# A change to a kernel

A Trainium2 kernel in raw Bass. Each change is traced through the code before it is run; then its result is given, and at the end why.

## The inputs

From the reference program:

~~~python
D_MODEL = 1024
BATCH = 1
SEQ = 512
DEPTH = 2
CTX_LEN = 256
GRID_W = 64
RWKV_HEAD_DIM = 64
RWKV_DIM = D_MODEL
RWKV_HEADS = RWKV_DIM // RWKV_HEAD_DIM
DECAY_LORA = 64
ICLR_LORA = 64
GATE_LORA = 128
CONV_DIM = D_MODEL // 2
CONV_WIDTH = 31
SGU_DIM = D_MODEL // 2
SGU_GROUPS = 8
CHUNK = 128
D_FF = ((8 * D_MODEL // 3 + 255) // 256) * 256
N_BRANCH = 3
NORM_EPS = 1e-6
LN_EPS = 1e-5
GN_EPS = 64e-5
OFF_R = 0
OFF_K = OFF_R + RWKV_DIM
OFF_V = OFF_K + RWKV_DIM
OFF_WF = OFF_V + RWKV_DIM
OFF_WB = OFF_WF + DECAY_LORA
OFF_AF = OFF_WB + DECAY_LORA
OFF_AB = OFF_AF + ICLR_LORA
OFF_G = OFF_AB + ICLR_LORA
RWKV_COLS = OFF_G + GATE_LORA
OFF_CONV = RWKV_COLS
OFF_SGU = OFF_CONV + 2 * CONV_DIM
OFF_GATE = OFF_SGU + 2 * SGU_DIM
P_IN = OFF_GATE + N_BRANCH * D_MODEL
kernel_name = "hybrid_rwkv7_conformer_sgu_prefix_dit"
~~~

The reference program's inputs, by name, type and shape:

~~~text
x: float32 [1, 512, 1024]
c: float32 [1, 1024]
ctx: float32 [1, 256, 1024]
c_ctx: float32 [1024]
w_mod: float32 [2, 1024, 6144]
b_mod: float32 [2, 6144]
norm1_g: float32 [2, 1024]
norm2_g: float32 [2, 1024]
w_in: float32 [2, 1024, 8576]
rwkv_shift: float32 [2, 3, 3456]
rwkv_w0: float32 [2, 2, 1024]
rwkv_w_up: float32 [2, 2, 64, 1024]
rwkv_a0: float32 [2, 2, 1024]
rwkv_a_up: float32 [2, 2, 64, 1024]
rwkv_g_up: float32 [2, 128, 1024]
rwkv_k_k: float32 [2, 1024]
rwkv_k_a: float32 [2, 1024]
rwkv_r_k: float32 [2, 1024]
rwkv_gn_g: float32 [2, 1024]
rwkv_gn_b: float32 [2, 1024]
rwkv_out: float32 [2, 1024, 1024]
conv_dw: float32 [2, 31, 512]
conv_dw_b: float32 [2, 512]
conv_ln_g: float32 [2, 512]
conv_ln_b: float32 [2, 512]
conv_out: float32 [2, 512, 1024]
sgu_ln_g: float32 [2, 512]
sgu_ln_b: float32 [2, 512]
sgu_w: float32 [2, 8, 128, 128]
sgu_b: float32 [2, 8, 128]
sgu_out: float32 [2, 512, 1024]
w_merge: float32 [2, 1024, 1024]
ffn_w_in: float32 [2, 1024, 5632]
ffn_w_out: float32 [2, 2816, 1024]
final_norm_g: float32 [1024]
~~~

## The kernel

This version passes the check below. Parts that the changes do not touch are left out, as marked.

~~~python
import itertools
from contextlib import ExitStack
import numpy as np
import concourse.bass as bass
from concourse import mybir
ALU = mybir.AluOpType
ACT = mybir.ActivationFunctionType
F32 = mybir.dt.float32
P = 128
D = 1024
DEPTH = 2
CTX = 256
LAT = 512
T = CTX + LAT
GRID_W = 64
KT = D // P
HD = 64
C = 64
NCH = T // C
# ... lines 20 to 25 left out
DFF = ((8 * D // 3 + 255) // 256) * 256
FT = DFF // P
# ... lines 28 to 35 left out
BW = 8 * P
# ... lines 37 to 40 left out
H = C // 2
# ... lines 42 to 58 left out
H0, LW, LA, LG = 0, 8, 9, 10
# ... lines 60 to 62 left out
SA, SW, BK = 16, 18, 20
KR = 24
PB, BKT, UV = 32, 40, 44
XT_, X_, T_ = 48, 49, 50
# ... lines 67 to 76 left out
YA0, X0 = 44, 36
CU, VTK, M0 = (12, 13, 15, 18), (14, 16, 17, 19), (55, 52, 53, 54, 14, 16, 17, 19)
CY, SU, SV = 24, 28, 32
H1, SGW, SGB, MTMP = 20, 52, 54, 22
# ... lines 81 to 86 stand in the diff
ACT0 = 12
class Steps:
    def __init__(self, sem, names, turns=1):
        self.sem, self.names, self.turns = sem, list(names), turns
        self.index = {n: i for i, n in enumerate(self.names)}
        assert len(self.index) == len(self.names)
        self.k = 0
    def at(self, name, turn=0):
        return self.sem, turn * len(self.names) + self.index[name] + 1
    def mark(self, name):
        assert self.names[self.k] == name, (self.names[self.k], name)
        self.k = (self.k + 1) % len(self.names)
        return self.sem, 1
# ... lines 100 to 102 left out
    return dict(PE=["w", "a", "g", "pad"],
                A=["raw0", "raw1", "raw2", "act0", "act2"],
                V=[f"s{n}{x}" for n in range(3) for x in "abc"])
# ... lines 106 to 108 left out
UP_ORDER = ((0, 0), (1, 1), (1, 0), (0, 1))
NLEV = 4
GRP = 4
# ... lines 112 to 165 left out
    def at(self, g, j=0):
        return self.sem, g * self.per + j + 1
# ... lines 168 to 173 left out
EXP, SIGMOID, LOG, GELU, SILU = 0, 2, 5, 11, 18
NORMS = {("norm1", 0): 0, ("norm2", 0): 1, ("norm1", 1): 2, ("norm2", 1): 3, ("final", 1): 4}
# ... lines 176 to 237 left out
    return dict(PE=list(GELU_EARLY) + [n for n in whole_flow(l) if n[0] != "t" or n[1] == "r"], A=a, V=v, G=SUMS + [n.replace("p", "m") for n in parts_of_merge() if n[1] != "0"])
# ... lines 239 to 241 left out
SUMS = [f"{x}{j}" for x in ("sa", "sq", "ya", "yq") for j in range(1, CT)]
LAST_TURN_TAPS = ((18, 0), (15, 15))
def names_out(per):
    return dict(PE=[f"o{h}{j}{n}" for h in range(2) for j in range(KT) for n in range(per)],
                V=[f"x{h}{j}" for h in range(2) for j in range(KT)])
# ... lines 247 to 252 stand in the diff
        pe += [f"p{n}.{j}" for n in PRODUCTS]
        a += [f"{x}{j}" for x in ("c", "sb", "s")]
        v += [f"{x}.{j}" for x in COMBINED] + [f"a{j}"]
        g += [f"w{n}.{j}" for n in (1, 2, 3, 4)]
    return dict(PE=pe, A=a, V=v, G=g)
# ... lines 258 to 260 left out
def build(nc, x_in, c_in, w_stream, ups_in, par_in, const_in, scanmask_in, sgu_w_in, sgu_b_in, out):
# ... lines 262 to 264 left out
    with ExitStack() as st:
        def sem(name):
            return st.enter_context(nc.semaphore(name))
        arena = st.enter_context(nc.sbuf_tensor("arena", [P, NSLOT * T], F32))
        ring = st.enter_context(nc.sbuf_tensor("ring", [P, 4 * BW], F32))
# ... lines 270 to 272 left out
        mod = st.enter_context(nc.sbuf_tensor("mod", [P, 48 * 2], F32))
        a_mod = st.enter_context(nc.sbuf_tensor("a_mod", [P, 2 * 2 * KT], F32))
        psum = st.enter_context(nc.psum_tensor("psum", [P, 4, 1024], F32))
        w_in = [sem(f"weights_in_{i}") for i in range(4)]
# ... lines 277 to 313 left out
        phases = {}
        def phase(key, names, turns=1, chunks=()):
            ph = {e: Steps(sem(f"{key}_{e}"), ns, turns) for e, ns in names.items() if ns}
# ... lines 317 to 323 stand in the diff
            phase(f"branch{l}", names_branch(l), 1, flow_chunks(l))
# ... lines 325 to 333 stand in the diff
        early, eg, eu = event("early_projected", 2 * len(EARLY)), event("early_gate", 4), event("early_product", 4)
        order = ["mod"]
        for l in range(DEPTH):
            order += [f"lora{l}", f"pairs{l}", f"branch{l}", f"res1{l}", f"ffn{l}", f"res2{l}"]
# ... lines 338 to 342 left out
        chunk_base, n = {}, 0
        for key in order:
# ... lines 345 to 352 left out
        def settle(eng):
            eng.sem_inc(s_settled, 1)
        def slot(n, a=0, b=T):
            return arena[:, n * T + a:n * T + b]
        def by_chunk(ap, c0=0):
# ... lines 358 to 423 left out
        def bank(b, rows=slice(0, P), a=0, z=512):
            return psum[rows, b // 2, b % 2 * 512 + a:b % 2 * 512 + z]
# ... lines 426 to 440 left out
        def cols(l):
            return 0 if l < DEPTH - 1 else CTX
        AFTER = (("norm1", 1), ("final", 1))
        NORM_FROM = {("norm2", 0): cols(0), ("norm1", 1): 0, ("norm2", 1): cols(1), ("final", 1): cols(1)}
# ... lines 445 to 455 left out
        def segs(a, b):
            return [(s, max(a, lo), min(b, hi)) for s, lo, hi in ((0, 0, CTX), (1, CTX, T)) if max(a, lo) < min(b, hi)]
# ... lines 458 to 460 left out
        def side_cols(c0, h):
            return ((c0, CUT), (CUT, T))[h]
        def project_two(eng, tiles, chunks, rhs, c0, ready):
            lhs = [chunk_blocks(n) for n in chunks]
            last = [None, None]
# ... lines 466 to 483 left out
        def arrived(eng, key, q):
            eng.wait_ge(w_in[q % 4], 16 * (chunk_base[key] // 4 + q // 4 + 1))
        def column_half(l, h):
            m = (T - cols(l)) // 2
            return cols(l) + h * m, cols(l) + (h + 1) * m
# ... lines 489 to 495 left out
        def w_sum(j, n):
            k = WSUM * T + (4 * (j % 2) + n - 1) * 4 * P
            return arena[:, k:k + 4 * P]
# ... lines 499 to 504 stand in the diff
        cond = arena[:, COND:COND + KT * 32].rearrange("p (k m) -> p k m", m=32)
        sgu_w = arena[:, SGW * T:SGW * T + GROUPS * P]
        sgu_b = arena[:, SGB * T:SGB * T + CT * P]
        block = st.enter_context(nc.Block())
        @block.sync
        def _(sp):
            last = {}
            def pair_loads(l):
                base = chunk_base[f"pairs{l}"]
                used = (zk, zr, zv)
                def chunk(n):
                    if n >= 4:
                        sp.wait_ge(*used[(n - 4) % 3].at(KT * l + (n - 4) // 3, 1))
                    elif n in last:
                        sp.wait_ge(*last[n])
# ... lines 520 to 537 left out
            def loads(key, names, freed):
                for q, name in enumerate(names):
                    if q % 4 in last:
                        sp.wait_ge(*last[q % 4])
                    load_chunk(sp, chunk_base[key] + q)
                    last[q % 4] = freed(name)
            first = phases["mod"]["PE"]
            for q in range(0, MOD_ITEMS, 2):
                if q >= 4:
                    sp.wait_ge(*first.at(f"m0.{q - 4}"))
# ... lines 548 to 550 left out
            for l in range(DEPTH):
                S = phases["lora"]["PE"]
                loads(f"lora{l}", lora_chunks, lambda name: S.at(name, l))
                pair_loads(l)
# ... lines 555 to 568 stand in the diff
            freed = {}
            def take(tile, reader):
                if freed.get(tile):
                    pe.wait_ge(*freed[tile])
                freed[tile] = reader
            def mod_item(m, q, n, S, name, key):
# ... lines 575 to 582 left out
                mm.then_inc(*S.mark(name))
            def mod_turn(m):
# ... lines 585 to 588 left out
                for j in range(4):
                    mm = pe.matmul(result[:, :, j, :], lhsT=slot(MODT, j * P, j * P + P), rhs=pick,
                                   start=True, stop=True, skip_group_check=True)
# ... lines 592 to 598 stand in the diff
                S = phases["mod"]["PE"]
                pe.wait_ge(*silu.at(0))
                for q in range(MOD_ITEMS):
                    mod_item(0, q, q, S, f"m0.{q}", "mod")
# ... lines 603 to 608 left out
            def lora_phase(l):
                n = NORMS["norm1", l]
                key, S = f"lora{l}", phases["lora"]["PE"]
# ... lines 612 to 623 left out
            def pair_phase(l):
# ... lines 625 to 644 left out
                def gelu_tiles():
                    S = phases[f"branch{l}"]["PE"]
# ... lines 647 to 773 left out
                def product(g, j):
                    d, first = j // 3, 4 * (j % 3)
                    pr = 2 + 2 * (j % 2)
                    for c in range(first, first + 4):
                        right = kr_tiles(g)[:, :, c, d]
                        at, n = (c - first) * P, (P if c * C >= y0 else C)
                        for h in range(2):
                            mm = mm64(bank(pr + h, a=at, z=at + n), bk_chunk(d, c, head(h)), right[head(h), 0:n // C], True, True)
                    mm.then_inc(pg.sem, 1)
# ... lines 783 to 994 left out
                        weave(("PE", l, t), s=dense(t), d=gelu_tiles())
                    else:
                        weave(("PE", l, t), d=dense(t))
            def branch_phase(l):
# ... lines 999 to 1057 left out
                for name in merge_flow(l):
# ... lines 1059 to 1069 left out
                    else:
# ... lines 1071 to 1081 left out
                        mov = (ya_, cv, sg)[b] if name[0] == "p" else hs
# ... lines 1083 to 1085 left out
            def out_phase(which, l, mov, per, ready, norm):
                c0 = cols(l)
                ph = phases[which]
                S, V = ph["PE"], ph["V"]
                for i in range(2 * KT):
                    h, j = divmod(i, KT)
                    tile = i % 3
                    a, b = side_cols(c0, h)
                    take(tile, V.at(f"x{h}{j}", l))
                    for n in range(per):
                        arrived(pe, f"{which}{l}", per * i + n)
                        for k, w in zip(range(8 * n, len(mov)), chunk_blocks(per * i + n)):
                            if i == 0:
                                pe.wait_ge(*ready(k))
                            mm = pe.matmul(psum[:, tile, a - c0:b - c0], lhsT=w, rhs=mov[k][:, a:b],
                                           start=(k == 0), stop=(k == len(mov) - 1), skip_group_check=True)
                        mm.then_inc(*S.mark(f"o{h}{j}{n}"))
                    if i == 1:
                        take(3, nr.at(NORMS[norm], 1))
# ... lines 1105 to 1110 stand in the diff
                c0, n = cols(l), NORMS["norm2", l]
                for i in range(2):
                    take(i, (A.at("s0", l), V.at("a0", l))[i])
                    arrived(pe, f"ffn{l}", i)
                for x, mm in zip("gu", project_two(pe, (0, 1), (0, 1), hs, c0, lambda k: hh.at(n, k))):
                    mm.then_inc(*S.mark(f"{x}0"))
                m = (T - c0) // 2
                G = ph["G"]
                for j in range(1, FT):
# ... lines 1120 to 1124 left out
                    for i in PRODUCTS:
                        left = {1: ring_half(2 * j, 0), 2: ring_half(2 * j, 1), 4: ring_half(2 * j + 1, 1),
                                3: w_sum(j, 4), 5: w_sum(j, 1), 6: w_sum(j, 2), 7: w_sum(j, 3)}[i]
                        right = {1: h_block(l, 0, 0), 2: h_block(l, 1, 0), 3: h_block(l, 1, 1), 4: h_sum(l, 4),
# ... lines 1129 to 1135 left out
                        if i == 4:
                            pe.wait_ge(*V.at("t4", l))
                            pe.wait_ge(*V.at(f"b3.{j}", l))
# ... lines 1139 to 1144 left out
                        mm.then_inc(*S.mark(f"p{i}.{j}"))
            first_phase()
            for l in range(DEPTH):
                lora_phase(l)
                pair_phase(l)
                branch_phase(l)
                last_of = [n for n in parts_of_merge() if n[1] != "0"]
# ... lines 1152 to 1158 stand in the diff
            for q in (1, 3):
                load_chunk(act, q)
            act.dma_start(arena[:, X0 * T:(X0 + KT) * T], x_in).then_inc(s_load, 16)
# ... lines 1162 to 1165 left out
            def tables(n):
                if loaded[0] != n:
                    act.add_instruction(mybir.InstLoadActFuncSet(name=nc.get_next_instruction_name(), engine=act.engine, act_func_set_id=n))
                    loaded[0] = n
# ... lines 1170 to 1183 left out
            def norm_rsqrt(n, sides, tile, c0):
                for h in sides:
                    a, b = side_cols(c0, h)
                    act.wait_ge(*nsum.at(n, h))
                    tables(LOG)
                    act.activation(slot(NT, a, b), psum[:, tile, CUT * h:CUT * h + b - a], ACT.Ln, bias=eps_c(0), scale=1.0 / D).then_inc(nln.sem, 1)
                for h in sides:
                    a, b = side_cols(c0, h)
                    act.wait_ge(*nln.at(n, h))
                    tables(EXP)
                    act.activation(slot(NT, a, b), slot(NT, a, b), ACT.Exp, scale=-0.5).then_inc(nr.sem, 1)
            def modulated(n, h, which, c0, j0=0, j1=KT):
                for j in range(j0, j1):
                    act.wait_ge(*xn.at(n, h * KT + j))
                    for s, a, b in segs(*side_cols(c0, h)):
                        shift = mod[:, 2 * (24 * which + j) + s:2 * (24 * which + j) + s + 1]
                        gain = a_mod[:, 2 * (KT * which + j) + s:2 * (KT * which + j) + s + 1]
                        ins = act.activation(slot(H0 + j, a, b), slot(H0 + j, a, b), ACT.Identity, bias=shift, scale=gain)
                    ins.then_inc(hh.sem, 1)
            def first_phase():
                S = phases["mod"]["PE"]
# ... lines 1205 to 1492 left out
            def branch_phase(l):
# ... lines 1494 to 1576 left out
                if l < DEPTH - 1:
                    act.wait_ge(*V.at(f"p1{KT - 1}"))
                    act.dma_start(par[:, :], par_in[l + 1, :, :]).then_inc(s_par, 16)
            def squares(which, l, norm, scales):
                tables(LOG)
                c0, n = NORM_FROM[norm], NORMS[norm]
                for i in range(2 * KT):
                    h, j = divmod(i, KT)
                    act.wait_ge(*phases[which]["V"].at(f"x{h}{j}", l))
                    square(i, c0)
                    if i == KT:
                        norm_rsqrt(n, (0,), 3, c0)
                        tables(LOG)
                    if scales is not None and KT < i <= KT + 4:
                        if i == KT + 1 and scales:
                            act.wait_ge(*modr.at(mod_thirds(l)[1], 1))
                        modulated(n, 0, scales, c0, 2 * (i - KT - 1), 2 * (i - KT))
# ... lines 1594 to 1599 stand in the diff
                A, V, PE = ph["A"], ph["V"], ph["PE"]
                c0 = cols(l)
                act.wait_ge(*PE.at("g0", l))
                act.activation(slot(YA0, c0), psum[:, 0, 0:T - c0], ACT.Silu).then_inc(*A.mark("s0"))
                m = (T - c0) // 2
                for j in range(1, FT):
                    b = 4 * (j % 2)
                    act.wait_ge(*PE.at(f"p1.{j}", l))
                    if j > 1:
                        act.wait_ge(*V.at(f"b2.{j - 1}", l))
                    act.activation(slot(PART, 0, m), bank(b, z=m), ACT.Copy).then_inc(*A.mark(f"c{j}"))
                    act.wait_ge(*V.at(f"d12.{j}", l))
                    act.wait_ge(*V.at(f"a{j - 1}", l))
                    act.activation(slot(YA0, *column_half(l, 1)), slot(MIX, 0, m), ACT.Silu).then_inc(*A.mark(f"sb{j}"))
                    act.wait_ge(*PE.at(f"p2.{j}", l))
                    act.activation(slot(YA0, *column_half(l, 0)), bank(b, z=m), ACT.Silu).then_inc(*A.mark(f"s{j}"))
            first_phase()
            for l in range(DEPTH):
                lora_phase(l)
                pair_phase(l)
# ... lines 1620 to 1626 stand in the diff
                third = m % MOD_TURNS
                if m == MOD_TURNS:
                    b, gain = const[:, C_EARLY:C_EARLY + 2 * KT], const[:, C_EARLY + 2 * KT:C_EARLY + 3 * KT]
# ... lines 1630 to 1634 left out
                dve.tensor_tensor(mod[:, 4 * KT * third:4 * KT * (third + 1)].rearrange("p (j s) -> p j s", s=2),
                                  bank(MOD_BANK[m], a=0, z=32).rearrange("p (j s) -> p j s", s=2),
                                  b[:, :, None].to_broadcast([P, 2 * KT, 2]), ALU.add).then_inc(modr.sem, 2 if third == 1 else 1)
                if third != 1:
                    dve.wait_ge(*modr.at(m, 0))
                    which, o = (0, 2 * KT) if third == 0 else (1, 2 * 4 * KT)
                    dve.scalar_tensor_tensor(
                        out=a_mod[:, 2 * KT * which:2 * KT * (which + 1)].rearrange("p (j s) -> p j s", s=2),
                        in0=mod[:, o:o + 2 * KT].rearrange("p (j s) -> p j s", s=2), scalar=1.0,
                        in1=gain[:, :, None].to_broadcast([P, KT, 2]), op0=ALU.add, op1=ALU.mult).then_inc(modr.sem, 1)
            def add_square(n, i, c0):
# ... lines 1646 to 1654 stand in the diff
                dve.wait_ge(*nr.at(n, h))
                for j in range(j0, j1):
                    dve.tensor_tensor(slot(H0 + j, a, b), slot(X0 + j, a, b), slot(NT, a, b), ALU.mult).then_inc(xn.sem, 1)
            def last_scaled(n, h, c0, j0=0, j1=KT):
                a, b = side_cols(c0, h)
                dve.wait_ge(*nr.at(n, h))
                for j in range(j0, j1):
                    dve.scalar_tensor_tensor(out=slot(H0 + j, a, b), in0=slot(X0 + j, a, b), scalar=par_c("fin", j), in1=slot(NT, a, b),
                                             op0=ALU.mult, op1=ALU.mult).then_inc(xn.sem, 1)
            def shift(V, l, raw, dst, w0, w1, w2, n0, n1, n2):
                dve.tensor_scalar(slot(dst), slot(raw), w1, None, ALU.mult).then_inc(*V.mark(n0))
                dve.wait_ge(*V.at(n0, l))
                for a, b in ((0, CTX), (CTX, T)):
                    ins = dve.scalar_tensor_tensor(out=slot(dst, a + 1, b), in0=slot(raw, a, b - 1), scalar=w0,
# ... lines 1669 to 1671 left out
                for a, b in ((0, CTX), (CTX, T)):
                    ins = dve.scalar_tensor_tensor(out=slot(dst, a, b - 1), in0=slot(raw, a + 1, b), scalar=w2,
                                                   in1=slot(dst, a, b - 1), op0=ALU.mult, op1=ALU.add)
                ins.then_inc(*V.mark(n2))
            def lora_phase(l):
                ph = phases["lora"]
# ... lines 1678 to 1683 left out
            def conv_tap(l, j, m):
# ... lines 1685 to 1693 left out
                lo, hi = max(0, -o), max(0, o)
                def add(out, in0):
                    return dve.scalar_tensor_tensor(out=out, in0=in0, scalar=w, in1=out, op0=ALU.mult, op1=ALU.add)
                if c0 == 0:
                    add(y[:, lo:CTX - hi], u[:, lo + o:CTX - hi + o])
                if l % 2 == 0:
                    gy, gu_ = (x[:, CTX:T].rearrange("p (r w) -> p r w", w=GRID_W) for x in (y, u))
                    ins = add(gy[:, :, lo:GRID_W - hi], gu_[:, :, lo + o:GRID_W - hi + o])
                else:
                    a, b, s = CTX + lo * GRID_W, T - hi * GRID_W, o * GRID_W
                    ins = add(y[:, a:b], u[:, a + s:b + s])
# ... lines 1705 to 1993 left out
                def scaled(name, ready, dst, r):
                    dve.wait_ge(*A.at(ready))
                    for j in range(CT):
                        dve.tensor_tensor(slot(dst + j, c0), slot(dst + j, c0), slot(r, c0), ALU.mult).then_inc(*V.mark(f"{name}{j}"))
# ... lines 1998 to 2041 left out
            def out_phase(which, l, gate, norm, scaled):
                c0, m = cols(l), NORMS[norm]
                V, PE = phases[which]["V"], phases[which]["PE"]
                last = PE.names[-1][3:]
                for i in range(2 * KT):
                    h, j = divmod(i, KT)
                    dve.wait_ge(*PE.at(f"o{h}{j}{last}", l))
                    for s, a, b in segs(*side_cols(c0, h)):
                        x = slot(X0 + j, a, b)
                        k = 2 * (gate * KT + j) + s
                        ins = dve.scalar_tensor_tensor(out=x, in0=psum[:, i % 3, a - c0:b - c0], scalar=mod[:, k:k + 1],
                                                       in1=x, op0=ALU.mult, op1=ALU.add)
                    ins.then_inc(*V.mark(f"x{h}{j}"))
                    if i:
                        add_square(m, i - 1, c0)
                    if KT < i <= KT + 4:
                        scaled(m, 0, c0, 2 * (i - KT - 1), 2 * (i - KT))
                add_square(m, 2 * KT - 1, c0)
                scaled(m, 1, c0)
            def ffn_phase(l):
                ph = phases["ffn"]
# ... lines 2063 to 2066 left out
                def summed(name, out, x, y, op):
                    dve.tensor_tensor(out, x, y, op).then_inc(*V.mark(name))
# ... lines 2069 to 2077 left out
                b2, b4 = slot(PART, m, 2 * m), slot(MIX, 0, m)
                lo, hi = (slot(YA0 + 1, *column_half(l, h)) for h in range(2))
                for j in range(1, FT):
                    p6, p5, p7 = (bank(4 * (j % 2) + n, z=m) for n in (1, 2, 3))
# ... lines 2082 to 2084 left out
                    dve.wait_ge(*V.at(f"b2.{j}", l))
                    dve.wait_ge(*PE.at(f"p5.{j}", l))
# ... lines 2087 to 2089 left out
                    dve.wait_ge(*V.at(f"b4.{j}", l))
                    dve.wait_ge(*PE.at(f"p7.{j}", l))
                    summed(f"d22.{j}", hi, p7, b4, ALU.add)
                    summed(f"b3.{j}", lo, p7, b2, ALU.add)
                    dve.wait_ge(*PE.at(f"p3.{j}", l))
                    dve.wait_ge(*V.at(f"d22.{j}", l))
                    summed(f"d12.{j}", b4, p5, b4, ALU.add)
                    dve.wait_ge(*PE.at(f"p4.{j}", l))
                    dve.wait_ge(*V.at(f"b3.{j}", l))
                    summed(f"d21.{j}", lo, lo, p7, ALU.subtract)
# ... lines 2100 to 2105 stand in the diff
                add_square(0, i, 0)
            normed(0, 0, 0)
            mod_ready(0)
            normed(0, 1, 0)
            for l in range(DEPTH):
                lora_phase(l)
                pair_phase(l)
                branch_phase(l)
                dve.wait_ge(s_x, 16 * KT * (l + 1))
# ... lines 2115 to 2121 stand in the diff
                y0 = cols(l)
                for p in range(KT):
                    g = KT * l + p
                    pool.wait_ge(*ya.at(g, 1))
                    pool.dma_start(ya_v[:, p:p + 1, y0:T], arena[:, None, GZ * T + y0:GZ * T + T]).then_inc(s_ya, 16)
            def branch_phase(l):
                ph = phases[f"branch{l}"]
                A, V, G = ph["A"], ph["V"], ph["G"]
                c0 = cols(l)
                def summed(name, ready, total, tiles):
                    for j in range(1, CT):
                        pool.wait_ge(*ready(j - 1))
                        pool.wait_ge(*ready(j))
                        if j > 1:
                            pool.wait_ge(*G.at(f"{name}{j - 1}"))
                        settle(pool)
                        first = tiles[0] if j == 1 else total
                        pool.tensor_tensor(slot(total, c0), slot(first, c0), slot(tiles[j], c0), ALU.add).then_inc(*G.mark(f"{name}{j}"))
# ... lines 2140 to 2155 left out
            def ffn_phase(l):
                ph = phases["ffn"]
                G, PE = ph["G"], ph["PE"]
                pool.wait_ge(*phases["res1"]["PE"].end(l))
                for j in range(1, FT):
                    arrived(pool, f"ffn{l}", 2 * j)
                    arrived(pool, f"ffn{l}", 2 * j + 1)
                    if j > 2:
                        pool.wait_ge(*PE.at(f"p2.{j - 2}", l))
                    w11, w12 = ring_half(2 * j, 0), ring_half(2 * j, 1)
                    w21, w22 = ring_half(2 * j + 1, 0), ring_half(2 * j + 1, 1)
                    settle(pool)
                    pool.tensor_tensor(w_sum(j, 1), w21, w22, ALU.add).then_inc(*G.mark(f"w1.{j}"))
                    pool.wait_ge(*G.at(f"w1.{j}", l))
                    settle(pool)
                    pool.tensor_tensor(w_sum(j, 2), w_sum(j, 1), w11, ALU.subtract).then_inc(*G.mark(f"w2.{j}"))
                    pool.tensor_tensor(w_sum(j, 3), w11, w21, ALU.subtract).then_inc(*G.mark(f"w3.{j}"))
# ... lines 2173 to 2182 stand in the diff
def blocks(w):
    return w.reshape(-1, P, P).transpose(1, 0, 2).reshape(P, -1)
def tiled(v):
    return v.reshape(-1, P).T
def weight_stream(x):
    out = []
    def put(w):
        if w.shape[1] < BW:
            w = np.concatenate([w, np.zeros((P, BW - w.shape[1]), np.float32)], 1)
        out.append(w)
    def tile(w, col):
        return blocks(w[:, col:col + P])
# ... lines 2195 to 2199 left out
    for l in range(DEPTH):
        w_in, up = x["w_in"][l], x["ffn_w_in"][l]
# ... lines 2202 to 2208 left out
        at = dict(cb=OFF_CONV + CONV, ca=OFF_CONV, su=OFF_SGU, sv=OFF_SGU + SGU, g0=OFF_GATE, g1=OFF_GATE + D, g2=OFF_GATE + 2 * D)
        for name in flow_chunks(l):
# ... lines 2211 to 2217 left out
            else:
                put(np.concatenate([tile(x["conv_out"][l], j * P), tile(x["sgu_out"][l], j * P)], 1))
        for j in list(range(KT)) * 2:
            put(tile(x["w_merge"][l], j * P))
# ... lines 2222 to 2231 stand in the diff
    for l in range(DEPTH):
        for p in range(KT):
            s = slice(p * P, p * P + P)
            for n, name in enumerate(("rwkv_w_up", "rwkv_a_up")):
# ... lines 2236 to 2238 left out
def parameters(x, l):
    cols = [tiled(x["b_mod"][l]), tiled(x["norm1_g"][l]), tiled(x["norm2_g"][l])]
# ... lines 2241 to 2249 left out
def constants(x):
# ... lines 2251 to 2259 left out
    for d in DIRS:
        after = (b > a) if d == 0 else (b < a)
        for name in MASKS + MASKS_H:
# ... lines 2263 to 2268 left out
            else:
                w = 2 ** int(name[2:])
                same = a // (2 * w) == b // (2 * w)
                up, lo = a % (2 * w) >= w, b % (2 * w) < w
# ... lines 2273 to 2310 left out
~~~

## The check

Each version is built for the chip and then run in the instruction-level simulator with its race detector on. The run must end, and the outputs must be finite and agree with the reference within bounds. A version can fail by a data race, a semaphore race, a deadlock, NaN or inf, wrong values, a read of memory that it has not written, or a refusal by the build. The simulator fills memory that was never written with NaN and refuses most reads of bytes that still belong to an earlier tile.

## Change 1, to the kernel above

~~~diff
--- before.py
+++ after.py
@@ -81,6 +81,7 @@
 G0 = 56
 NT = 60
 HSUM, WSUM, PART, MIX = 46, 54, 8, 9
+PART_D, ROW_A, ROW_B = 44, 45, 60
 COND, MODT = WK + NCH * P, 59
 assert COND + KT * 32 <= NSLOT * T
 MOD_BANK = (6, 6, 7, 6, 6, 7)
@@ -247,6 +248,34 @@
 PRODUCTS = (1, 6, 5, 7, 3, 4, 2)
 FREE_BANK = {1: 0, 6: 1, 5: 2, 7: 3, 3: 2, 4: 3, 2: 0}
 COMBINED = ("b2", "b4", "d22", "b3", "d12", "d21")
+DOWN_STEPS = 9
+DOWN_MID = (1, 6, 5, 7, 3, 4, 2)
+DOWN_BANK = {1: 0, 6: 1, 5: 2, 7: 3, 3: 4, 4: 5, 2: 6}
+DOWN_SUMS = ("b2", "b4", "d22", "b3", "d12", "d21", "d11")
+DOWN_T = {(1, 0): 34, (2, 0): 46, (4, 0): 48, (1, 1): 50, (2, 1): 52, (4, 1): 3, (1, 2): 5, (2, 2): 7, (4, 2): 9}
+DOWN_LATE = ((2, 0), (4, 0), (1, 1), (3, 1), (2, 1), (4, 1), (1, 2), (3, 2), (2, 2), (4, 2))
+LAST = (KT - 2, KT - 1)
+def down_order():
+    out = [(0, 1), (0, 2), (1, 1), (1, 2)] + [(s, i) for s in (0, 1) for i in (7, 5, 6, 3, 4)]
+    return out + [(s, i) for s in range(2, DOWN_STEPS) for i in DOWN_MID]
+def down_last(s):
+    return f"r{[i for n, i in down_order() if n == s][-1]}.{s}"
+def down_blocks(c):
+    return 4 if c < 2 else 3
+def last_chunks():
+    return [f"o{h}{j}{c}" for h in range(2) for j in LAST for c in range(3)]
+def down_chunks():
+    return [f"{x}{s}" for s in range(DOWN_STEPS) for x in "ab"] + last_chunks() + ["pad0", "pad1"]
+def names_down():
+    pe = [f"r{i}.{s}" for s, i in down_order()] + last_chunks()
+    a, v = [], ["t1.0", "t3.0"] + [f"t{n}.{c}" for n, c in DOWN_LATE]
+    for p in range(3):
+        a += [f"c{p}"] + [f"q{j}" for j in (2 * p, 2 * p + 1)]
+        v += [f"{x}.{p}" for x in DOWN_SUMS] + [f"{x}{j}" for x in "xe" for j in (2 * p, 2 * p + 1)]
+    a += [f"q{j}{h}" for h in range(2) for j in LAST]
+    v += [f"{x}{j}0" for x in "xe" for j in LAST] + [f"{x}{j}1" for j in LAST for x in "xe"]
+    g = [f"w{n}.{s}" for s in range(DOWN_STEPS) for n in (1, 2, 3, 4)] + [n.replace("o", "w") for n in last_chunks()]
+    return dict(PE=pe, A=a, V=v, G=g)
 def names_ffn():
     pe, a, v, g = ["g0", "u0"], ["s0"], ["t1", "t2", "t3", "t4", "a0"], []
     for j in range(1, FT):
@@ -317,7 +346,7 @@
             ph["chunks"] = list(chunks)
             phases[key] = ph
         lora_chunks = ["w", "a", "g", "pad"]
-        res1_chunks, res2_chunks = names_out(1)["PE"], names_out(3)["PE"]
+        res1_chunks = names_out(1)["PE"]
         phase("mod", dict(PE=[f"m0.{q}" for q in range(MOD_ITEMS)]))
         phase("lora", names_lora(), DEPTH, lora_chunks)
         for l in range(DEPTH):
@@ -325,9 +354,11 @@
         phase("res1", names_out(1), DEPTH, res1_chunks)
         phase("ffn", names_ffn(), DEPTH, [f"{x}{j}" for j in range(FT) for x in "gu"])
         ffn_freed = {f"{x}{j}": f"p2.{j}" if j else f"{x}0" for j in range(FT) for x in "gu"}
-        phase("res2", names_out(3), DEPTH, res2_chunks)
+        phase("res2", names_down(), DEPTH, down_chunks())
+        down_freed = {f"{x}{s}": down_last(s) for s in range(DOWN_STEPS) for x in "ab"}
         silu, zero = event("condition_silu"), event("condition_zero")
         modx, modt, modr = event("mod_copied"), event("mod_turned"), event("mod_ready", 2)
+        plain = {NORMS["norm1", 0]: 0, NORMS["norm2", 0]: 1, NORMS["norm2", 1]: 2}
         sq, nsum, nln, nr = event("square", 2 * KT), event("square_sum", 2), event("norm_log", 2), event("norm_rsqrt", 2)
         sqa = event("squares_added", 2 * (KT - 1))
         xn, hh = event("normed", 2 * KT), event("modulated", 2 * KT)
@@ -499,6 +530,24 @@
         def ring_half(n, k_half):
             a = n % 4 * BW + k_half * 4 * P
             return ring[:, a:a + 4 * P]
+        def act_block(l, c, k_half, h):
+            n, (a, b) = down_blocks(c), column_half(l, h)
+            k = (ACT0 + 8 * c + n * k_half) * T
+            return arena[:, k:k + n * T].rearrange("p (k t) -> p k t", t=T)[:, :, a:b]
+        def act_sum(l, n, c):
+            if n == 3:
+                return act_block(l, c, 0, 1)
+            m, k, nb = (T - cols(l)) // 2, DOWN_T[n, c] * T, down_blocks(c)
+            return arena[:, k:k + nb * m].rearrange("p (k t) -> p k t", t=m)
+        def down_sum(s, n):
+            k = WSUM * T + (4 * (s % 2) + n - 1) * 4 * P
+            return arena[:, k:k + down_blocks(s % 3) * P]
+        def last_sum(u):
+            k = WSUM * T + (4 + u % 4) * 4 * P
+            return arena[:, k:k + down_blocks(u % 3) * P]
+        def down_half(n, c, k_half):
+            a = n % 4 * BW + k_half * 4 * P
+            return ring[:, a:a + down_blocks(c) * P]
         def load_chunk(eng, n):
             eng.dma_start(ring[:, None, (n % 4) * BW:(n % 4 + 1) * BW], w_v[:, n:n + 1, :]).then_inc(w_in[n % 4], 16)
         hs = [slot(H0 + j) for j in range(KT)]
@@ -555,14 +604,20 @@
                 B = phases[f"branch{l}"]
                 done = {name: early.at(l, 2 * n + 1) for n, name in enumerate(EARLY)}
                 loads(f"branch{l}", B["chunks"], lambda name: done[name] if name in done else B["PE"].at("p10" if name == "p20" else name))
-                for key, names in (("res1", res1_chunks), ("ffn", phases["ffn"]["chunks"]), ("res2", res2_chunks)):
+                for key, names in (("res1", res1_chunks), ("ffn", phases["ffn"]["chunks"]), ("res2", down_chunks()[:-2])):
                     S2 = phases[key]["PE"]
-                    loads(f"{key}{l}", names, lambda name: S2.at(ffn_freed.get(name, name), l))
+                    loads(f"{key}{l}", names, lambda name: S2.at(ffn_freed.get(name, down_freed.get(name, name)), l))
+                for q in (len(down_chunks()) - 2, len(down_chunks()) - 1):
+                    sp.wait_ge(*last[q % 4])
+                    load_chunk(sp, chunk_base[f"res2{l}"] + q)
+                    last[q % 4] = w_in[q % 4], 16 * (chunk_base[f"res2{l}"] // 4 + q // 4 + 1)
             for h in range(2):
                 a, b = side_cols(CTX, h)
                 for j in range(KT):
                     sp.wait_ge(*xn.at(NORMS["final", 1], h * KT + j))
                     sp.dma_start(out[:, j:j + 1, a - CTX:b - CTX], arena[:, None, (H0 + j) * T + a:(H0 + j) * T + b]).then_inc(s_out, 16)
+            for sem_pad, n in (last[2], last[3]):
+                sp.wait_ge(sem_pad, n)
             sp.wait_ge(s_out, 32 * KT)
         @block.tensor
         def _(pe):
@@ -592,7 +647,10 @@
                 mm.then_inc(modt.sem, 1)
             def norm_sum(n, h, tile, c0):
                 a, b = side_cols(c0, h)
-                pe.wait_ge(*sqa.at(n, (h + 1) * (KT - 1) - 1))
+                if n in plain:
+                    pe.wait_ge(*sqa.at(plain[n], (h + 1) * (KT - 1) - 1))
+                else:
+                    pe.wait_ge(*phases["res2"]["V"].at(f"e{LAST[1]}{h}", 0 if n == NORMS["norm1", 1] else 1))
                 pe.matmul(psum[:, tile, CUT * h:CUT * h + b - a], lhsT=ones, rhs=slot(H0, a, b),
                           start=True, stop=True, skip_group_check=True).then_inc(nsum.sem, 1)
             def first_phase():
@@ -1105,6 +1163,67 @@
                     if i == KT + 1:
                         norm_sum(NORMS[norm], 0, 3, NORM_FROM[norm])
                 norm_sum(NORMS[norm], 1, 3, NORM_FROM[norm])
+            def down_phase(l, norm):
+                c0, ph = cols(l), phases["res2"]
+                S, A, V, G, F = ph["PE"], ph["A"], ph["V"], ph["G"], phases["ffn"]["V"]
+                m, key = (T - c0) // 2, f"res2{l}"
+                read_by = {1: "c", 6: "b2", 5: "b4", 7: "b3", 3: "d12", 4: "d21", 2: "d11"}
+                begun = set()
+                for s, i in down_order():
+                    p, c = divmod(s, 3)
+                    nb = down_blocks(c)
+                    if (s, i) == (0, 1):
+                        pe.wait_ge(*F.at(f"a{FT - 2}", l))
+                    if (s, i) == (0, 2) or (s, i) == (2, 1):
+                        pe.wait_ge(*F.at(f"a{FT - 1}", l))
+                    if (p, i) not in begun and p:
+                        pe.wait_ge(*(A if i == 1 else V).at(f"{read_by[i]}{p - 1}" if i == 1 else f"{read_by[i]}.{p - 1}", l))
+                    arrived(pe, key, 2 * s)
+                    arrived(pe, key, 2 * s + 1)
+                    if i in (5, 6, 7):
+                        pe.wait_ge(*V.at(f"t{i - 4 if i > 5 else 1}.{c}", l))
+                        pe.wait_ge(*G.at(f"w{i - 4 if i > 5 else 1}.{s}", l))
+                    if i == 4:
+                        pe.wait_ge(*V.at(f"t4.{c}", l))
+                    if i == 3:
+                        pe.wait_ge(*G.at(f"w4.{s}", l))
+                    left = {1: down_half(2 * s, c, 0), 2: down_half(2 * s, c, 1), 4: down_half(2 * s + 1, c, 1),
+                            3: down_sum(s, 4), 5: down_sum(s, 1), 6: down_sum(s, 2), 7: down_sum(s, 3)}[i]
+                    right = {1: act_block(l, c, 0, 0), 2: act_block(l, c, 1, 0), 3: act_block(l, c, 1, 1), 4: act_sum(l, 4, c),
+                             5: act_sum(l, 1, c), 6: act_sum(l, 2, c), 7: act_sum(l, 3, c)}[i]
+                    for k in range(nb):
+                        mm = pe.matmul(bank(DOWN_BANK[i], z=m), lhsT=left[:, k * P:k * P + P], rhs=right[:, k],
+                                       start=((p, i) not in begun and k == 0), stop=(c == 2 and k == nb - 1), skip_group_check=True)
+                    begun.add((p, i))
+                    mm.then_inc(*S.mark(f"r{i}.{s}"))
+                half = column_half(l, 1)[0]
+                for u, name in enumerate(last_chunks()):
+                    h, j, c = (int(x) for x in name[1:])
+                    q, nb = 2 * DOWN_STEPS + u, down_blocks(c)
+                    lo, hi = side_cols(c0, h)
+                    b = 2 * h + LAST.index(j)
+                    if c == 0:
+                        pe.wait_ge(*(A.at("c2", l) if b == 0 else V.at(("b2.2", "b4.2", "b3.2")[b - 1], l)))
+                    if c == 0 and u == 0:
+                        pe.wait_ge(*V.at("d11.2", l))
+                    arrived(pe, key, q)
+                    pe.wait_ge(*G.at(name.replace("o", "w"), l))
+                    for k_half in range(2):
+                        for k in range(nb):
+                            plain_w, mov = down_half(q, c, k_half)[:, k * P:k * P + P], slot(ACT0 + 8 * c + nb * k_half + k)
+                            sum_w = last_sum(u)[:, k * P:k * P + P]
+                            pieces = [(lo, hi, plain_w)] if k_half == 0 else [(lo, min(hi, half), plain_w), (max(lo, half), hi, sum_w)]
+                            for a, z, w in pieces:
+                                if a < z:
+                                    mm = pe.matmul(bank(b, a=a - lo, z=z - lo), lhsT=w, rhs=mov[:, a:z], start=(c + k_half + k == 0),
+                                                   stop=(c == 2 and k_half == 1 and k == nb - 1), skip_group_check=True)
+                    mm.then_inc(*S.mark(name))
+                    if (h, j, c) == (1, LAST[0], 0):
+                        norm_sum(NORMS[norm], 0, 3, NORM_FROM[norm])
+                norm_sum(NORMS[norm], 1, 3, NORM_FROM[norm])
+                freed.clear()
+                freed[0], freed[1], freed[2] = V.at(f"x{LAST[1]}0", l), V.at(f"x{LAST[1]}1", l), V.at("d21.2", l)
+                freed[3] = nr.at(NORMS[norm], 1)
             def ffn_phase(l):
                 ph = phases["ffn"]
                 S, A, V = ph["PE"], ph["A"], ph["V"]
@@ -1152,7 +1271,7 @@
                 ready1 = lambda k: phases[f"branch{l}"]["G"].at([n for n in last_of if n[2] == str(k)][-1].replace("p", "m"))
                 out_phase("res1", l, [slot(M0[j]) for j in range(KT)], 1, ready1, ("norm2", l))
                 ffn_phase(l)
-                out_phase("res2", l, [slot(ACT0 + j) for j in range(FT)], 3, lambda k: phases["ffn"]["V"].at(f"a{k}", l), AFTER[l])
+                down_phase(l, AFTER[l])
         @block.scalar
         def _(act):
             act.dma_start(cvec[:, :], c_in).then_inc(s_cond, 16)
@@ -1594,6 +1713,38 @@
                 norm_rsqrt(n, (1,), 3, c0)
                 if scales is not None:
                     modulated(n, 1, scales, c0)
+            def down_phase(l, norm, scales):
+                A, V, PE = phases["res2"]["A"], phases["res2"]["V"], phases["res2"]["PE"]
+                c0, n = NORM_FROM[norm], NORMS[norm]
+                m = (T - c0) // 2
+                tables(LOG)
+                for p in range(3):
+                    act.wait_ge(*PE.at(f"r1.{3 * p + 2}", l))
+                    if p:
+                        act.wait_ge(*V.at(f"d11.{p - 1}", l))
+                    act.activation(slot(PART_D, 0, m), bank(0, z=m), ACT.Copy).then_inc(*A.mark(f"c{p}"))
+                    for j in (2 * p, 2 * p + 1):
+                        act.wait_ge(*V.at(f"x{j}", l))
+                        if j > 2:
+                            act.wait_ge(*V.at(f"e{j - 2}", l))
+                        act.activation(slot(H0 + (1 + j % 2 if j else 0), c0), slot(X0 + j, c0), ACT.Square).then_inc(*A.mark(f"q{j}"))
+                def side_square(j, h):
+                    a, b = side_cols(c0, h)
+                    act.wait_ge(*V.at(f"x{j}{h}", l))
+                    act.wait_ge(*V.at(f"e{j - 2}" if not h else f"e{LAST[1]}0", l))
+                    act.activation(slot(H0 + 1 + j % 2, a, b), slot(X0 + j, a, b), ACT.Square).then_inc(*A.mark(f"q{j}{h}"))
+                for j in LAST:
+                    side_square(j, 0)
+                norm_rsqrt(n, (0,), 3, c0)
+                if scales is not None:
+                    modulated(n, 0, scales, c0, 0, 4)
+                side_square(LAST[0], 1)
+                if scales is not None:
+                    modulated(n, 0, scales, c0, 4, KT)
+                side_square(LAST[1], 1)
+                norm_rsqrt(n, (1,), 3, c0)
+                if scales is not None:
+                    modulated(n, 1, scales, c0)
             def ffn_phase(l):
                 tables(SILU)
                 ph = phases["ffn"]
@@ -1620,7 +1771,7 @@
                 branch_phase(l)
                 squares("res1", l, ("norm2", l), 1)
                 ffn_phase(l)
-                squares("res2", l, AFTER[l], 0 if l < DEPTH - 1 else None)
+                down_phase(l, AFTER[l], 0 if l < DEPTH - 1 else None)
         @block.vector
         def _(dve):
             def mod_ready(m):
@@ -1646,9 +1797,9 @@
                 h, j = divmod(i, KT)
                 if j:
                     a, b = side_cols(c0, h)
-                    dve.wait_ge(*sq.at(n, i))
+                    dve.wait_ge(*sq.at(plain[n], i))
                     if j > 1:
-                        dve.wait_ge(*sqa.at(n, h * (KT - 1) + j - 2))
+                        dve.wait_ge(*sqa.at(plain[n], h * (KT - 1) + j - 2))
                     dve.tensor_tensor(slot(H0, a, b), slot(H0, a, b), slot(H0 + j, a, b), ALU.add).then_inc(sqa.sem, 1)
             def normed(n, h, c0, j0=0, j1=KT):
                 a, b = side_cols(c0, h)
@@ -2100,6 +2251,89 @@
                     dve.wait_ge(*V.at(f"d21.{j}", l))
                     dve.wait_ge(*A.at(f"s{j}", l))
                     summed(f"a{j}", slot(ACT0 + j, c0), slot(YA0, c0), slot(YA0 + 1, c0), ALU.mult)
+                    if j == 9:
+                        stream_sum(l, 1, 0)
+                        stream_sum(l, 3, 0)
+            def stream_sum(l, n, c):
+                V = phases["res2"]["V"]
+                b11, b12, b21, b22 = (act_block(l, c, k, h) for k in range(2) for h in range(2))
+                x, y = {1: (b12, b11), 2: (b22, act_sum(l, 1, c)), 3: (b12, b22), 4: (act_sum(l, 2, c), b21)}[n]
+                if n in (2, 3):
+                    dve.wait_ge(*V.at(f"t1.{c}", l))
+                if n == 4:
+                    dve.wait_ge(*V.at(f"t2.{c}", l))
+                dve.wait_ge(*phases["ffn"]["V"].at(f"a{min(8 * c + 7, FT - 1)}", l))
+                dve.tensor_tensor(act_sum(l, n, c), x, y, ALU.subtract).then_inc(*V.mark(f"t{n}.{c}"))
+            def down_phase(l, norm, scaled):
+                c0, n, ph = cols(l), NORMS[norm], phases["res2"]
+                A, V, PE = ph["A"], ph["V"], ph["PE"]
+                m = (T - c0) // 2
+                def summed(name, out, x, y, op):
+                    dve.tensor_tensor(out, x, y, op).then_inc(*V.mark(name))
+                def updated(j, a, b, product):
+                    for s, lo, hi in segs(a, b):
+                        k = 2 * (5 * KT + j) + s
+                        x = slot(X0 + j, lo, hi)
+                        ins = dve.scalar_tensor_tensor(out=x, in0=product(lo, hi), scalar=mod[:, k:k + 1], in1=x, op0=ALU.mult, op1=ALU.add)
+                    return ins
+                for k, c in DOWN_LATE:
+                    stream_sum(l, k, c)
+                p1, b2 = slot(PART_D, 0, m), slot(PART_D, m, 2 * m)
+                d11, d12 = (slot(ROW_A, *column_half(l, h)) for h in range(2))
+                d21, d22 = (slot(ROW_B, *column_half(l, h)) for h in range(2))
+                p6, p5, p7, p3, p4, p2 = (bank(k, z=m) for k in range(1, 7))
+                for p in range(3):
+                    s = 3 * p + 2
+                    dve.wait_ge(*A.at(f"c{p}", l))
+                    dve.wait_ge(*PE.at(f"r6.{s}", l))
+                    summed(f"b2.{p}", b2, p6, p1, ALU.add)
+                    dve.wait_ge(*V.at(f"b2.{p}", l))
+                    dve.wait_ge(*PE.at(f"r5.{s}", l))
+                    summed(f"b4.{p}", d12, p5, b2, ALU.add)
+                    dve.wait_ge(*V.at(f"b4.{p}", l))
+                    dve.wait_ge(*PE.at(f"r7.{s}", l))
+                    summed(f"d22.{p}", d22, p7, d12, ALU.add)
+                    summed(f"b3.{p}", d21, p7, b2, ALU.add)
+                    dve.wait_ge(*PE.at(f"r3.{s}", l))
+                    dve.wait_ge(*V.at(f"d22.{p}", l))
+                    summed(f"d12.{p}", d12, p3, d12, ALU.add)
+                    dve.wait_ge(*PE.at(f"r4.{s}", l))
+                    dve.wait_ge(*V.at(f"b3.{p}", l))
+                    summed(f"d21.{p}", d21, d21, p4, ALU.subtract)
+                    dve.wait_ge(*PE.at(f"r2.{s}", l))
+                    summed(f"d11.{p}", d11, p2, p1, ALU.add)
+                    dve.wait_ge(*V.at(f"d11.{p}", l))
+                    for j, row in ((2 * p, ROW_A), (2 * p + 1, ROW_B)):
+                        updated(j, c0, T, lambda lo, hi: slot(row, lo, hi)).then_inc(*V.mark(f"x{j}"))
+                    for j in (2 * p, 2 * p + 1):
+                        dve.wait_ge(*A.at(f"q{j}", l))
+                        if j:
+                            if j > 1:
+                                dve.wait_ge(*V.at(f"e{j - 1}", l))
+                            summed(f"e{j}", slot(H0, c0), slot(H0, c0), slot(H0 + 1 + j % 2, c0), ALU.add)
+                        else:
+                            dve.sem_inc(*V.mark("e0"))
+                def side_updated(j, h):
+                    a, b = side_cols(c0, h)
+                    dve.wait_ge(*PE.at(f"o{h}{j}2", l))
+                    at = 2 * h + LAST.index(j)
+                    updated(j, a, b, lambda lo, hi: bank(at, a=lo - a, z=hi - a)).then_inc(*V.mark(f"x{j}{h}"))
+                def side_added(j, h):
+                    a, b = side_cols(c0, h)
+                    dve.wait_ge(*A.at(f"q{j}{h}", l))
+                    dve.wait_ge(*V.at(f"e{LAST[0] - 1}" if j == LAST[0] else f"e{LAST[0]}{h}", l))
+                    summed(f"e{j}{h}", slot(H0, a, b), slot(H0, a, b), slot(H0 + 1 + j % 2, a, b), ALU.add)
+                for j in LAST:
+                    side_updated(j, 0)
+                for j in LAST:
+                    side_added(j, 0)
+                scaled(n, 0, c0, 0, 4)
+                side_updated(LAST[0], 1)
+                side_added(LAST[0], 1)
+                scaled(n, 0, c0, 4, KT)
+                side_updated(LAST[1], 1)
+                side_added(LAST[1], 1)
+                scaled(n, 1, c0)
             dve.memset(cond, 0.0).then_inc(zero.sem, 1)
             dve.wait_ge(s_load, 48)
             for i in range(2 * KT):
@@ -2115,7 +2349,7 @@
                 dve.wait_ge(*modr.at(mod_thirds(l)[1], 1))
                 out_phase("res1", l, 2, ("norm2", l), normed)
                 ffn_phase(l)
-                out_phase("res2", l, 5, AFTER[l], normed if l < DEPTH - 1 else last_scaled)
+                down_phase(l, AFTER[l], normed if l < DEPTH - 1 else last_scaled)
         @block.gpsimd
         def _(pool):
             def pair_phase(l):
@@ -2173,10 +2407,40 @@
                     pool.wait_ge(*G.at(f"w2.{j}", l))
                     settle(pool)
                     pool.tensor_tensor(w_sum(j, 4), w12, w_sum(j, 2), ALU.subtract).then_inc(*G.mark(f"w4.{j}"))
+            def down_phase(l):
+                ph, key = phases["res2"], f"res2{l}"
+                G, PE = ph["G"], ph["PE"]
+                for s in range(DOWN_STEPS):
+                    c = s % 3
+                    arrived(pool, key, 2 * s)
+                    arrived(pool, key, 2 * s + 1)
+                    if s < 2:
+                        pool.wait_ge(*phases["ffn"]["PE"].at(f"p2.{FT - 2 + (s - FT) % 2}", l))
+                    else:
+                        pool.wait_ge(*PE.at(down_last(s - 2), l))
+                    w11, w12 = down_half(2 * s, c, 0), down_half(2 * s, c, 1)
+                    w21, w22 = down_half(2 * s + 1, c, 0), down_half(2 * s + 1, c, 1)
+                    settle(pool)
+                    pool.tensor_tensor(down_sum(s, 1), w21, w22, ALU.add).then_inc(*G.mark(f"w1.{s}"))
+                    pool.wait_ge(*G.at(f"w1.{s}", l))
+                    settle(pool)
+                    pool.tensor_tensor(down_sum(s, 2), down_sum(s, 1), w11, ALU.subtract).then_inc(*G.mark(f"w2.{s}"))
+                    pool.tensor_tensor(down_sum(s, 3), w21, w11, ALU.subtract).then_inc(*G.mark(f"w3.{s}"))
+                    pool.wait_ge(*G.at(f"w2.{s}", l))
+                    settle(pool)
+                    pool.tensor_tensor(down_sum(s, 4), w12, down_sum(s, 2), ALU.subtract).then_inc(*G.mark(f"w4.{s}"))
+                chunks = last_chunks()
+                for u, name in enumerate(chunks):
+                    q, c = 2 * DOWN_STEPS + u, u % 3
+                    arrived(pool, key, q)
+                    pool.wait_ge(*PE.at(down_last(DOWN_STEPS - 2) if u < 4 else chunks[u - 4], l))
+                    settle(pool)
+                    pool.tensor_tensor(last_sum(u), down_half(q, c, 0), down_half(q, c, 1), ALU.add).then_inc(*G.mark(name.replace("o", "w")))
             for l in range(DEPTH):
                 pair_phase(l)
                 branch_phase(l)
                 ffn_phase(l)
+                down_phase(l)
 def seq(d):
     ctx, lat = list(range(CTX_CH)), list(range(CTX_CH, NCH))
     return ctx + lat if d == 0 else ctx[::-1] + lat[::-1]
@@ -2222,10 +2486,20 @@
         for j in range(FT):
             put(tile(up, j * P))
             put(tile(up, DFF + j * P))
-        for j in list(range(KT)) * 2:
-            w = np.concatenate([tile(x["ffn_w_out"][l], j * P), np.zeros((P, 3 * BW - FT * P), np.float32)], 1)
-            for n in range(3):
-                put(w[:, n * BW:(n + 1) * BW])
+        gap = np.zeros((P, P), np.float32)
+        def down(j, c):
+            w = tile(x["ffn_w_out"][l], j * P)[:, c * BW:(c + 1) * BW]
+            put(w if c < 2 else np.concatenate([w[:, :3 * P], gap, w[:, 3 * P:], gap], 1))
+        for p in range(KT // 2 - 1):
+            for c in range(3):
+                down(2 * p, c)
+                down(2 * p + 1, c)
+        for h in range(2):
+            for j in LAST:
+                for c in range(3):
+                    down(j, c)
+        for n in range(2):
+            put(np.zeros((P, BW), np.float32))
     return np.concatenate(out, 0)
 def up_blocks(x):
     out = np.zeros((DEPTH, KT, P, NUP), np.float32)
~~~

### Trace

1. The diff in order.
   - Constants place new buffers: PART_D 44, ROW_A 45, ROW_B 60 and the DOWN_* tables. DOWN_STEPS is 9 and LAST is (6, 7).
   - The phase "res2" gets new PE/A/V/G step names and 32 chunks instead of 48.
   - `plain` renumbers the users of sq and sqa.
   - New views: act_block, act_sum, down_sum, last_sum, down_half.
   - SP loads the new chunks plus two pad chunks.
   - PE: norm_sum waits on e70/e71 for the new norms; down_phase uses banks 0 to 6, then 0 to 3.
   - ACT: copies c0 to c2 and squares into slots 0, 1, 2.
   - DVE: stream_sum (two calls inside ffn at j=9) and down_phase.
   - Pool: weight sums for 9 steps and 12 last chunks.
   - weight_stream is reordered, with a gap and pads.

2. Sizes. D_FF is 2816, so FT=22. Chunks c=0 and 1 hold 8 blocks; c=2 holds 6, stored as 3, gap, 3, gap. That makes 1024 columns, and `down_half` at `k_half * 4 * P` with 3 blocks skips the gaps. Stream count: 3·3·2 + 12 + 2 = 32, equal to down_chunks. Order is (2p,c),(2p+1,c), so step s=3p+c owns chunks 2s and 2s+1. Old 48 and new 32 are both multiples of 4, so ring phase is kept.

3. Algebra. Weight sums: S1=w21+w22, S2=S1-w11, S3=w21-w11, S4=w12-S2. Stream sums: T1=b12-b11, T2=b22-T1, T3=b12-b22, T4=T2-b21. S3 and T3 both have the usual sign flipped, so product 7 is unchanged. DVE forms b2=p6+p1, b4=p5+b2, d22=p7+b4, d12=p3+b4, d21=p7+b2-p4, d11=p2+p1: the Winograd results. ROW_A gets row 2p and ROW_B row 2p+1.

4. T3 overwrites b12. Do rows 6 and 7 still come out? For second-half columns they compute w1·(b12-b22)+(w1+w2)·b22 = w1·b12+w2·b22. With l=0, half=384: side 0 pieces are (0,384) plain and (384,512) sum; side 1 only sum. With l=1, half=512 and each side has one piece. Both are right, taking CUT as 512 (its line is left out; the bank layout implies it).

5. Slots, m=384. T tiles: 34-35, 46-53, 3-4, then 1.5 slots each from 5, 7 and 9. Activations fill 12-33 and X 36-43. Squares use 0, 1, 2. No overlap. Could t2.0 in slot 46 overwrite h sums that PE still reads? DVE reaches it after issuing a21, which waits `A.at(f"s{j}")`, and s21 waits p2.21, the last product. Matmuls complete in program order, so that closes it, and also slots 3 to 10.

6. The early pair at j=9: t1.0 waits ffn a7, covering slots 12-19. t3.0 waits t1.0 before overwriting b12. V names start "t1.0","t3.0", matching the marks. The rest follow DOWN_LATE order.

7. PSUM at entry. r1.0 uses bank 0, last held by j=20; `F.at(f"a{FT - 2}", l)` follows s20, its last reader. r2.0 uses bank 6, a j=21 bank; it waits a21, and every later bank follows that on PE. For p=1, bank 3 waits b3.0, the second of its two readers. Accumulation: each product keeps its own bank and `start` comes once per (p,i), so no bits are cleared midway. Last chunks use banks 0-3 after c2, b2.2, b4.2, b3.2. norm_sum takes banks 6 and 7; d11.2 was awaited at u=0. DVE operations have one PSUM input each.

8. PART_D and ROW_A are YA0 and YA0+1, read by a21. c0 waits r1.2, which follows the PE wait for a21. c1 waits d11.0, the last p1 reader. ROW_B is NT: norm_rsqrt writes it only after nsum, hence after e70, which chains from x5 through q5, e5 and e60.

9. Squares and sums. q3 waits e1, q4 waits e2, q60 waits e4, q70 waits e5, q61 waits e70. Slot reuse is covered. V order x60,x70,e60,e70,x61,e61,x71,e71 matches DVE's calls.

10. Can the tail deadlock? norm_sum(0) comes after o160, which needs w160; Pool there waits o062, already issued. It needs e70, hence q70 and x70, hence o072: earlier. DVE then scales 0-3, does x61 and waits q61; ACT modulates 0-3 and then does q61. DVE then scales 4-7 and ACT modulates those before q71, which needs x71 after that scaling. No cycle.

11. Ring and Pool. Chunk 4 waits down_last(0)=r4.0; r3.0 waited w4.0, so Pool's reads are over. Steps s≥2 wait r4 or r2 of s-2, the buffer's previous owner. s=0 waits p2.20 and s=1 waits p2.21. last_sum uses quarters 4-7, last owned by s=7; `down_last(DOWN_STEPS - 2)` is r2.7. Then u waits chunk u-4. Pads 30 and 31 wait for chunks 26 and 27; their own arrival becomes `last`, and SP waits for both at the end.

12. `dve.sem_inc(*V.mark("e0"))` follows x0 and x1 after a wait on q0. Could it land before x1 completes, letting ACT's wait for x1 pass on e0's increment? q0 needs only x0, so x1 may be in flight. The Trainium skill's PSUM page warns that a sequencer increment is no completion signal, though one on a drain is. Which kind `sem_inc` emits is not shown; `settle` uses the same call on Pool before dependent operations. This is the one open point: it would be a semaphore race at x1 if the increment is not held.

13. Handover. freed[0]=x70, freed[1]=x71, freed[2]=d21.2 and freed[3]=nr cover banks 0-7. `plain` maps norms 0, 1, 3 to turns 0, 1, 2, the order of the remaining square passes. xn and hh order is still side 0 then side 1.

14. Weighing: algebra, layout, bank reuse, ring and tail close. The riskiest new memory access, T sums over live h sums, is closed by the s21/p2.21 chain. The e0 increment remains a doubt, resting on how `sem_inc` is lowered. The forecast is a pass, with a semaphore race as the main alternative.

Verdict before the run: it passes the check (chance of passing: 62 in 100).

### Result

The version failed with a semaphore race.

~~~text
SemaphoreRace: Activation (I-33607) waits for semaphore $214 res2_V >= 21, which can be met by DVE (I-38414) (incremented it to 21) and also by DVE (I-38416) (incremented it to 22): on hardware the wait may pass after either.
~~~

## Trying a fix

Step 12 found this: `res2_V` has 12 stream sums, seven combinations, then x0=20, x1=21, e0=22. ACT's wait for 21 is x1; I-38416 is `dve.sem_inc` for e0, unordered behind I-38414. It needs a DVE wait on x1 first.

~~~diff
--- before.py
+++ after.py
@@ -2313,4 +2313,5 @@
                             summed(f"e{j}", slot(H0, c0), slot(H0, c0), slot(H0 + 1 + j % 2, c0), ALU.add)
                         else:
+                            dve.wait_ge(*V.at("x1", l))
                             dve.sem_inc(*V.mark("e0"))
                 def side_updated(j, h):
~~~

The new wait puts the increment to 22 after the one to 21 in both layers, so it is ordered after everything that ACT's wait counts. x1 is issued earlier on DVE and needs nothing later, so no deadlock follows, and no count changes. Later e steps are tensor operations that complete in queue order. The remaining risk is a fault in the tail or the last chunks that this race hid. Chance of passing: 77 in 100.

The patched version passed the check.

The run confirms that ordering `e0` after `x1` clears the race and that no fault in the tail or last chunks was hidden behind it; the patched version was not run on a chip. This cures the fault: DVE's next wait is for `q1`, which surely follows `x1` only once `e0` does. No overlap and no part of the change is given up. No other printed line adds a bare increment to `res2_V`.

## Why change 1 failed

The deciding rule is the Trainium skill's PSUM page: sem ops are sequencer-only, and the sequencer waits for earlier instructions to be dispatched, not completed. An increment that a wait did not count, but that could help meet it in place of one it counted, is safe only when it is ordered after the wait or after the increments that the wait counted; `e0` was ordered after neither.

Before the change, DVE's steps of this phase came from `out_phase`, where every increment rode on the `scalar_tensor_tensor` that wrote the row, as `ins.then_inc(*V.mark(f"x{h}{j}"))`. No bare increment shared the counter.

By that page a chip could pass the wait early and square unfinished row-1 columns, spoiling the norm's sum (not run).

The trace in hindsight. Step 12 stopped short, though it quoted the right line, asked whether `e0` could land before `x1`, and saw why: "q0 needs only x0, so x1 may be in flight." It then stated "Which kind `sem_inc` emits is not shown", and step 14 forecast a pass in spite of that doubt. The PSUM page it cited lists "nop, sem ops" as sequencer-only, so the kind was available. The use of the same call in `settle` was no support: that one raises `s_settled`, and no printed line waits on it, whereas `e0` shares `res2_V` with a pending wait for `x1`.

Of the `x` and `e` names, step 9 checked only the tail's order against DVE's calls. Matching program order to name order does not prove that a sequencer increment lands after the compute increment before it.

To carry over. When a change adds a bare semaphore increment to a counter that compute instructions also raise, take each wait that does not count it, and check that it is ordered after that wait or after the completion of the increments that the wait counted. A wait on a consumer of the first compute instruction does not cover the second.
